# A change to a kernel

A Trainium2 kernel in raw Bass. Each change is traced through the code before it is run; then its result is given, and at the end why.

## The inputs

From the reference program:

~~~python
D_MODEL = 2048
BATCH = 1
SEQ = 256
DEPTH = 1
N_HEADS = 16
Q_LORA_RANK = 512
KV_LORA_RANK = 512
QK_NOPE_DIM = 128
QK_ROPE_DIM = 64
V_HEAD_DIM = 128
ROPE_THETA = 10000.0
ATTN_WIDTH = N_HEADS * V_HEAD_DIM
Q_BLOCK = 128
POOL_WIDTH = D_MODEL // 2
POOL_WINDOWS = (2, 4, 8, 16)
POOL_GROUPS = len(POOL_WINDOWS)
POOL_GROUP_DIM = POOL_WIDTH // POOL_GROUPS
N_MEM = 256
MEM_HEADS = 4
MEM_HEAD_DIM = D_MODEL // MEM_HEADS
D_FF = 5632
CONV_WIDTH = 3
EPS = 1e-6
IN_SIZES = (Q_LORA_RANK, KV_LORA_RANK, QK_ROPE_DIM, POOL_WIDTH, D_MODEL, D_MODEL)
D_IN = Q_LORA_RANK + KV_LORA_RANK + QK_ROPE_DIM + POOL_WIDTH + 2 * D_MODEL
kernel_name = "hybrid_mla_pool_memxattn_convffn"
_drawn_inputs = setup_inputs
def setup_inputs(seed: int = 0) -> dict:
    key = jax.random.key(seed)
    ks = iter(jax.random.split(key, 40))
    L = DEPTH
    def w(shape, fan_in):
        return jax.random.normal(next(ks), shape, jnp.float32) * fan_in ** -0.5
    def gain(shape):
        return 1.0 + 0.05 * jax.random.normal(next(ks), shape, jnp.float32)
    x = jax.random.normal(next(ks), (BATCH, SEQ, D_MODEL), jnp.float32)
    mem = jax.random.normal(next(ks), (BATCH, N_MEM, D_MODEL), jnp.float32)
    offset = jax.random.randint(next(ks), (BATCH, 1), 0, 4096, jnp.int32)
    positions = (offset + jnp.arange(SEQ, dtype=jnp.int32)[None, :]).astype(jnp.int32)
    return {
        "x": x,
        "mem": mem,
        "positions": positions,
        "g_mix_pre": gain((L, D_MODEL)),
        "w_in": w((L, D_MODEL, D_IN), D_MODEL),
        "g_q_a": gain((L, Q_LORA_RANK)),
        "w_q_b": w((L, Q_LORA_RANK, N_HEADS * (QK_NOPE_DIM + QK_ROPE_DIM)), Q_LORA_RANK),
        "g_kv_a": gain((L, KV_LORA_RANK)),
        "w_kv_b": w((L, KV_LORA_RANK, N_HEADS * (QK_NOPE_DIM + V_HEAD_DIM)), KV_LORA_RANK),
        "w_attn_br": w((L, ATTN_WIDTH, D_MODEL), ATTN_WIDTH),
        "w_pool_grp": w((L, POOL_GROUPS, POOL_GROUP_DIM, POOL_GROUP_DIM), POOL_GROUP_DIM),
        "pool_scale": gain((L, POOL_WIDTH)),
        "w_pool_br": w((L, POOL_WIDTH, D_MODEL), POOL_WIDTH),
        "w_mix_out": w((L, D_MODEL, D_MODEL), D_MODEL),
        "g_mix_post": gain((L, D_MODEL)),
        "g_mem_pre": gain((L, D_MODEL)),
        "g_mem_kv": gain((L, D_MODEL)),
        "w_mem_q": w((L, D_MODEL, D_MODEL), D_MODEL),
        "w_mem_kv": w((L, D_MODEL, 2 * D_MODEL), D_MODEL),
        "w_mem_o": w((L, D_MODEL, D_MODEL), D_MODEL),
        "g_mem_post": gain((L, D_MODEL)),
        "g_ffn_pre": gain((L, D_MODEL)),
        "w_ffn_in": w((L, D_MODEL, 2 * D_FF), D_MODEL),
        "conv_w": w((L, CONV_WIDTH, 2 * D_FF), CONV_WIDTH),
        "conv_b": 0.01 * jax.random.normal(next(ks), (L, 2 * D_FF), jnp.float32),
        "w_ffn_out": w((L, D_FF, D_MODEL), D_FF),
        "g_ffn_post": gain((L, D_MODEL)),
    }
def setup_inputs(seed=0):
    import zlib
    import numpy as np
    out = dict(_drawn_inputs(seed))
    spreads = {}
    factors = {'g_q_a': 7.245, 'g_kv_a': 4.976, 'conv_b': 7.934, 'pool_scale': 7.794}
    for name, (base, spread) in spreads.items():
        noise = np.random.default_rng([zlib.crc32(name.encode()), seed]).standard_normal(out[name].shape)
        drawn = base * np.exp(spread * noise) if base else spread * noise
        out[name] = __import__('jax').numpy.asarray(drawn.astype(out[name].dtype))
    for name, factor in factors.items():
        out[name] = (out[name] * factor).astype(out[name].dtype)
    return out
~~~

## The kernel

This version passes the check below. Parts that the changes do not touch are left out, as marked.

~~~python
from contextlib import ExitStack
import numpy as np
import concourse.bass as bass
from concourse import mybir
ALU = mybir.AluOpType
ACT = mybir.ActivationFunctionType
AX = mybir.AxisListType
F32 = mybir.dt.float32
F32R = mybir.dt.float32r
I32 = mybir.dt.int32
P = 128
NEG = -1.0e30
# ... lines 13 to 15 left out
RAW_SLOTS = 4
AHEAD = 4
# ... lines 18 to 22 left out
def hybrid_layer(nc, a, out, x3_spill):
    S, D = a["x"].shape[1:]
    TT = S // P
# ... lines 26 to 33 left out
    DFF = a["w_ffn_out"].shape[1]
    KF = DFF // P
    NC = 512
    ND = D // NC
    NF = DFF // NC
    QPAIR = 2 * (NOPE + ROPE)
    SCALE = float((NOPE + ROPE) ** -0.5)
    MHD = D // 4
# ... lines 42 to 46 left out
    V_YP = V_GRP + 4
    V_ATT = V_YP + ND * KP // 2
    V_YA = V_ATT + NH // 2 * 12
    V_MIX = V_YA + ND * 8
    V_MKV = V_MIX + ND * 8
    V_MQ = V_MKV + 2 * ND * 8
# ... lines 53 to 59 stand in the diff
    U_MKV = U_MIX + ND
    U_MQ = U_MKV + 2 * ND
    U_MO = U_MQ + ND
    U_FIN = U_MO + ND
    U_FOUT = U_FIN + 1
    T_X, T_Q, T_C, T_D, T_Y, T_O = 0, 8, 10, 12, 16, 20
# ... lines 66 to 73 left out
    N_X, N_Q, N_C, N_MEM, N_Y1, N_X2, N_Y2, N_X3, N_Y3 = range(9)
# ... lines 75 to 77 left out
    def rows(name):
        return a[name][0].rearrange("(k p) n -> p k n", p=P)
# ... lines 80 to 87 left out
    def sb(scope, name, shape, dt=F32):
        return scope.enter_context(nc.sbuf_tensor(name, shape, dt))
    def sem(name):
        return ctx.enter_context(nc.semaphore(name))
    raw = sb(ctx, "raw", [P, RAW_SLOTS, 2, 2 * NC])
    whi = sb(ctx, "whi", [P, AHEAD, 2 * NC], F32R)
    wlo = sb(ctx, "wlo", [P, AHEAD, 2 * NC], F32R)
# ... lines 95 to 98 left out
    part = sb(ctx, "part", [P, 9, TT, 4])
# ... lines 100 to 102 left out
    rstd = sb(ctx, "rstd", [P, 9, TT])
# ... lines 104 to 146 left out
    pairs.close()
    mix.close()
    memp = ExitStack()
    memk = sb(memp, "memk", [P, KD, S])
    memv = sb(memp, "memv", [P, TT, D])
    kch = sb(memp, "kch", [P, TT, NC])
    mmax = sb(memp, "mmax", [P, TT])
    mnmax = sb(memp, "mnmax", [P, TT])
    msum = sb(memp, "msum", [P, TT])
    mrsum = sb(memp, "mrsum", [P, TT])
    memp.close()
# ... lines 158 to 173 stand in the diff
    gpost3 = asum[:, :, :, :].rearrange("p m j s -> p (m j s)")
    a_sb = asum[:, 0, :, :].rearrange("p j s -> p (j s)").rearrange("p (t n) -> p t n", t=TT)
    ones = cu[:, 0, 0:P]
    rdiag = cu[:, 1, :].rearrange("p (t s) -> p t s", t=TT)
    mq_sb = bufY[:, :, 0:NC]
    mv_sb = bufY[:, :, NC:2 * NC]
# ... lines 180 to 182 left out
    psum = ctx.enter_context(nc.psum_tensor("bank", [P, 8, 512], F32))
    bank = [psum[:, i, :] for i in range(8)]
    acc = bank[0:2]
    tr = bank[2:4]
# ... lines 187 to 189 left out
    FIRST = ((0, 4), (2, 6))
    w_loaded = [sem(f"w_loaded{s}") for s in range(RAW_SLOTS)]
    hi_done, lo_done, w_used = sem("hi_done"), sem("lo_done"), sem("w_used")
    acc0_ready = sem("acc0_ready")
    acc_out = [sem("acc0_out"), sem("acc1_out")]
    t_filled, t_hi, t_out = sem("t_filled"), sem("t_hi"), sem("t_out")
    at_filled, at_out = sem("at_filled"), sem("at_out")
    x_in = [sem(f"x_in{q}") for q in range(ND)]
    gm_in, g_in, c_in, pos_in = sem("gm_in"), sem("g_in"), sem("c_in"), sem("pos_in")
    ident_ok, consts_ok, pm_ok, pm_step = sem("ident_ok"), sem("consts_ok"), sem("pm_ok"), sem("pm_step")
    part_zero = sem("part_zero")
    sq_done, sum_done, var_done, std_done, rstd_done = (sem(n) for n in (
        "sq_done", "sum_done", "var_done", "std_done", "rstd_done"))
    rope_step, trig_ok, abs_ok, rope_ok, ang_ok = (sem(n) for n in (
        "rope_step", "trig_ok", "abs_ok", "rope_ok", "ang_ok"))
    s_filled, s_max, s_nmax, s_exp, s_rsum, s_norm = (sem(n) for n in (
        "s_filled", "s_max", "s_nmax", "s_exp", "s_rsum", "s_norm"))
    mp_ok, kpe_zero, kpe_copied = sem("mp_ok"), sem("kpe_zero"), sem("kpe_copied")
    mrg_mul, mrg_ok = sem("mrg_mul"), sem("mrg_ok")
    mem_in, x_again, gpost_in = sem("mem_in"), sem("x_again"), sem("gpost_in")
    y_gained, res_done = sem("y_gained"), sem("res_done")
    mv_ok, m_filled, m_max, m_nmax, m_exp, m_rsum, m_norm = (sem(n) for n in (
        "mv_ok", "m_filled", "m_max", "m_nmax", "m_exp", "m_rsum", "m_norm"))
    mpT_filled, mpT_out = sem("mpT_filled"), sem("mpT_out")
    spill, x3_in, stored = sem("spill"), sem("x3_in"), sem("stored")
    ga_filled, conv_step, gconv, uconv, gelu_ok, f_mul, f_hi, f_lo = (sem(n) for n in (
# ... lines 216 to 221 stand in the diff
        return 8 + X3_ORDER.index((j, t)) + 1
    def normed(n, t=TT - 1):
        return n + 1 + (t if n in (N_Y2, N_Y3) else 0) + (1 if n > N_Y2 else 0)
    def filled(f):
        return f + 1 if isinstance(f, int) and f < T_Y else f + 1 - 4
    def width(v):
        if V_KPE <= v < V_GRP:
# ... lines 229 to 236 stand in the diff
    def kpe_halves(v):
        both = whi[:, v % AHEAD, 0:8 * ROPE].rearrange("p (k n) -> p k n", n=2 * ROPE)
        src = raw[:, (v // 2) % RAW_SLOTS, v % 2, 0:4 * ROPE].rearrange("p (k n) -> p k n", n=ROPE)
        return both[:, :, 0:ROPE], both[:, :, ROPE:2 * ROPE], src
    SQ = {}
    count = 0
# ... lines 243 to 248 stand in the diff
        def load(c, cs, src, n, kts=4):
            s = cs % RAW_SLOTS
            if not (isinstance(c, int) and c < RAW_SLOTS):
                sp.wait_ge(lo_done, 2 * c - 2 * RAW_SLOTS + 2)
            if n == NC:
                dst = raw[:, s, :, :].rearrange("p u (k n) -> p (u k) n", n=n)[:, 0:kts, :]
                sp.dma_start(dst, src).then_inc(w_loaded[s], 32)
            else:
                per = kts // 2
                for h in range(2):
                    dst = raw[:, s, h, 0:per * n].rearrange("p (k n) -> p k n", n=n)
                    sp.dma_start(dst, src[:, h * per:(h + 1) * per, :]).then_inc(w_loaded[s], 16)
        def x_quarter(q):
            sp.dma_start(bufX[:, :, q * NC:(q + 1) * NC], tok[:, :, q * NC:(q + 1) * NC]).then_inc(x_in[q], 16)
# ... lines 263 to 269 left out
        for name, row, k in (("g_mem_pre", G_MEM, KD), ("g_mem_kv", G_MEMKV, KD), ("g_ffn_pre", G_FFN, KD),
                             ("g_q_a", G_Q, KL), ("g_kv_a", G_KV, KL), ("pool_scale", G_POOL, KP)):
            sp.dma_start(grow[row:row + k, :], a[name][0].rearrange("(k p) -> k p", p=P)).then_inc(g_in, 16)
        sp.dma_start(crow[:, 0:3, :], a["conv_w"][0].rearrange("c (f p) -> f c p", p=P)).then_inc(c_in, 16)
        sp.dma_start(crow[:, 3, :], a["conv_b"][0].rearrange("(f p) -> f p", p=P)).then_inc(c_in, 16)
# ... lines 275 to 283 left out
        with sp.Fori(0, ND // 2) as i:
            for m in range(2):
                for j in range(2):
                    load(V_YP // 2 + 4 * i + 2 * m + j, 2 * m + j,
                         rows("w_pool_br")[:, 4 * j:4 * j + 4, bass.ds(i * 2 * NC + m * NC, NC)], NC)
        with sp.Fori(0, NH // 4) as i:
            for m in range(2):
                c = V_ATT // 2 + 12 * i + 6 * m
                load(c, 6 * m, w_qb[:, :, bass.ds(i * 2 * QPAIR + m * QPAIR, QPAIR)], QPAIR)
                load(c + 1, 6 * m + 1, w_kvb[:, :, bass.ds(i * 2 * NC + m * NC, NC)], NC)
                for j in range(4):
                    load(c + 2 + j, 6 * m + 2 + j,
                         w_in[:, 4 * j:4 * j + 4, bass.ds(i * NC + (C_GA, C_GP)[m], NC)], NC)
        for name, v, n in (("w_attn_br", V_YA, ND), ("w_mix_out", V_MIX, ND), ("w_mem_kv", V_MKV, 2 * ND),
                           ("w_mem_q", V_MQ, ND), ("w_mem_o", V_MO, ND)):
            with sp.Fori(0, n) as i:
                column(v // 2 + 4 * i, rows(name), i * NC)
# ... lines 301 to 312 stand in the diff
            sp.dma_start(outtok[:, t, o], y3[:, t, o]).then_inc(stored, 16)
        sp.wait_ge(stored, 16 * 8)
    @block.gpsimd
    def _(pool):
        pool.memset(ident[:, :], 0.0).then_inc(pm_step, 1)
# ... lines 318 to 321 left out
        for j in range(HALF):
            last = pool.memset(invf[:, j:j + 1], float(freq[j]))
        last.then_inc(consts_ok, 1)
        pool.memset(kpe[:, :, :], 0.0).then_inc(kpe_zero, 1)
        for g, w in enumerate(WINDOWS):
            pool.memset(pm1[:, g, :], 1.0 / w)
            last = pool.memset(pm0[:, g, w - 1:S], 1.0 / w)
            for t in range(w - 1):
                last = pool.memset(pm0[:, g, t:t + 1], 1.0 / (t + 1))
        last.then_inc(pm_step, 1)
        pool.wait_ge(pm_step, 2)
        n = 2
        for g, w in enumerate(WINDOWS):
            for pm, queries in ((pm0, S), (pm1, P)):
# ... lines 336 to 343 left out
                pool.tensor_tensor(pm[:, g, 0:P], pm[:, g, 0:P], ident[:, :], ALU.subtract).then_inc(pm_ok, 1)
        pool.memset(mask[:, :], 0.0).then_inc(mp_ok, 1)
        pool.wait_ge(mp_ok, 1)
        for b in (0, 2):
            last = pool.affine_select(out=mask[:, b * P:(b + 1) * P], in_=mask[:, b * P:(b + 1) * P],
                                      compare_op=ALU.is_ge, fill=NEG, base=0, pattern=[[-1, P]],
                                      channel_multiplier=1)
            last.then_inc(consts_ok, 1)
        with pool.Fori(0, ND) as i:
            for t in range(TT):
                pool.wait_ge(acc_out[t], U_ATT + 6 * i + 6)
                ya = bufY[:, t, bass.ds(i * NC, NC)]
                pool.tensor_tensor(ya, ya, gp_sb[:, t, :], ALU.mult).then_inc(mp_ok, 1)
        def post(n, y, gain, k, cols=ND):
            pool.wait_ge(gpost_in, 16 * (k + 1))
            for j in range(cols):
                for t in range(TT):
                    pool.wait_ge(sq_done, SQ[n] + 2 * j + t + 1)
                    ya = y[:, t, j * NC:(j + 1) * NC]
# ... lines 363 to 371 left out
    def _(pe):
        def half(t, vs, lhs, kts, n, u, first, last):
            s = vs % AHEAD
            if first and not (isinstance(u, int) and u == 0):
                pe.wait_ge(acc_out[t], u)
            for kk, k in enumerate(kts):
                hi, lo = lhs(0, k)[:, t * P:(t + 1) * P], lhs(1, k)[:, t * P:(t + 1) * P]
                wh, wl = whi[:, s, kk * n:(kk + 1) * n], wlo[:, s, kk * n:(kk + 1) * n]
                f, l = first and kk == 0, last and kk == len(kts) - 1
                pe.matmul(acc[t][:, 0:n], hi, wh, start=f, stop=False)
                pe.matmul(acc[t][:, 0:n], hi, wl, start=False, stop=False)
                mm = pe.matmul(acc[t][:, 0:n], lo, wh, start=False, stop=l)
            return mm
        def unit(v, vs, lhs, kts, n, u, first, last):
            pe.wait_ge(lo_done, v + 1)
            mm = half(0, vs, lhs, kts, n, u, first, last)
            if last:
                mm.then_inc(acc0_ready, 1)
            half(1, vs, lhs, kts, n, u, first, last).then_inc(w_used, 1)
# ... lines 391 to 485 left out
        for g in range(4):
# ... lines 487 to 491 left out
            for j in range(2):
                dst = four[g][:, j * S:(j + 1) * S]
                for c in range(2):
                    o = c * 2 * P + j * P
                    wh, wl = whi[:, s, o:o + P], wlo[:, s, o:o + P]
# ... lines 497 to 516 left out
        with pe.Fori(0, NH // 4) as i:
            for m in range(2):
                v, u, f = V_ATT + 24 * i + 12 * m, U_ATT + 6 * i + 3 * m, A_PAIR + 10 * i + 5 * m
                pair, fs = 2 * i + m, A_PAIR + 5 * m
                for k in range(12):
# ... lines 522 to 546 left out
                    if k in (7, 8):
                        h = k - 7
                        pe.wait_ge(at_out, f + 3)
                        for t in range(TT):
                            w = (t + 1) * P
                            dst = sc[h][:, t * P:t * P + w]
# ... lines 553 to 563 left out
                    if k == 11:
                        pe.wait_ge(at_out, f + 5)
                        t_wait(T_O + pair)
                        for h in range(2):
                            vcol = slice((2 * h + 1) * P, (2 * h + 2) * P)
                            dst = tr[(T_O + m) % 2]
# ... lines 570 to 722 left out
        def turned(v, vs, m, k):
            pe.wait_ge(lo_done, v + 1)
            s = vs % AHEAD
            for kk in range(2):
                kt = 2 * k + kk
                for j in range(4):
                    dst = bank[FIRST[m][j // 2] + j % 2]
# ... lines 730 to 734 left out
            mm.then_inc(w_used, 1)
        def ffn_turn(i, first):
            for k in range(4 if first else 0, 16):
# ... lines 738 to 741 left out
                else:
                    if not first and k == 0:
                        pe.wait_ge(gconv, 2 * i)
                    if not first and k == 8:
                        pe.wait_ge(uconv, 2 * i)
# ... lines 747 to 753 left out
        for t in range(TT):
            for k in range(4):
                if t == 0:
                    pe.wait_ge(lo_done, V_FIN + k + 1)
                if k % 2 == 0:
                    pe.wait_ge(t_out, T_X3 + 2 * t + k // 2 + 1)
                mm = half(t, k, lhsA, (2 * k, 2 * k + 1), NC, U_FIN, k == 0, False)
                if t == 1:
                    mm.then_inc(w_used, 1)
                if (t, k) in X3_FILL:
                    x3_fill(X3_FILL.index((t, k)) + 2)
                if t == 1 and k == 0:
                    x3_fill(4)
                    x3_fill(5)
        ffn_turn(0, True)
# ... lines 769 to 796 stand in the diff
        def hi(v, vs):
            if isinstance(v, int) and v >= N_UNITS:
                return
            c = (vs // 2) % RAW_SLOTS
            turn = v // 8 if isinstance(v, int) else None
            act.wait_ge(w_loaded[c], 32 * (turn + 1))
            if v >= AHEAD:
                act.wait_ge(w_used, v - AHEAD + 1)
            if isinstance(v, int) and V_KPE <= v < V_GRP:
                his, _, src = kpe_halves(v)
                act.activation(his, src, ACT.Copy).then_inc(hi_done, 1)
                return
            w = width(v)
            act.activation(whi[:, vs % AHEAD, 0:w], raw[:, c, vs % 2, 0:w], ACT.Copy).then_inc(hi_done, 1)
        def hi_at(base, i, per, k):
            ks = base + k + AHEAD
            c = (ks // 2) % RAW_SLOTS
            if isinstance(i, int):
                v = ks + per * i
                if v < N_UNITS:
                    hi(v, v)
                return
            act.wait_ge(w_loaded[c], 32 * (ks // 8 + 1) + i * (4 * per))
            act.wait_ge(w_used, base + k + 1 + i * per)
            w = width(ks)
            act.activation(whi[:, ks % AHEAD, 0:w], raw[:, c, ks % 2, 0:w], ACT.Copy).then_inc(hi_done, 1)
        def evac(u, v, dst, n=None, width=NC, func=ACT.Copy):
            if n is not None:
                act.wait_ge(rstd_done, normed(n))
            for t in range(TT):
                if t == 0:
                    act.wait_ge(acc0_ready, u + 1)
                else:
                    act.wait_ge(w_used, v + 1)
                scale = 1.0 if n is None else rstd[:, n, t:t + 1]
                act.activation(dst[t], acc[t][:, 0:width], func, scale=scale).then_inc(acc_out[t], 1)
        def square(n, k, src, dst=None):
# ... lines 834 to 836 left out
            act.activation(sc[0][:, :], src, ACT.Square,
                           accum_out=part[:, n, t, j:j + 1] if dst is None else dst).then_inc(sq_done, 1)
# ... lines 839 to 841 left out
        def square_of(n, t):
            act.wait_ge(sq_done, SQ[n] + 6 + t)
            act.activation(sc[0][:, :], acc[t][:, :], ACT.Square,
                           accum_out=part[:, n, t, ND - 1:ND]).then_inc(sq_done, 1)
        def root_of(n, t):
            act.wait_ge(var_done, normed(n, t))
            act.activation(std[:, n, t:t + 1], var[:, n, t:t + 1], ACT.Sqrt).then_inc(std_done, 1)
        def t_split(f, fs, dst, scale=None, ready=None, banks=tr, gains=gcol):
# ... lines 850 to 856 left out
        def at_copy(f, fs, dst, width=512, parts=P):
# ... lines 858 to 933 left out
        with act.Fori(0, NH // 4) as i:
            for m in range(2):
                v, u, f = V_ATT + 24 * i + 12 * m, U_ATT + 6 * i + 3 * m, A_PAIR + 10 * i + 5 * m
                pair, fs = 2 * i + m, A_PAIR + 5 * m
                for k in range(12):
# ... lines 939 to 954 left out
                    if k in (8, 9):
                        h = k - 8
                        act.wait_ge(s_nmax, 2 * pair + h + 1)
                        for t in range(TT):
                            pr = prob[:, h, t * P:(2 * t + 1) * P]
                            act.activation(pr, pr, ACT.Exp, bias=nmax[:, h, t:t + 1], scale=SCALE,
                                           accum_out=ssum[:, h, t:t + 1]).then_inc(s_exp, 1)
# ... lines 962 to 973 left out
        def branch_out(u, n, v, dst, y):
            for t in range(TT):
                if t == 0:
                    act.wait_ge(acc0_ready, u + n + 1)
                else:
                    act.wait_ge(w_used, v + 1)
                act.activation(dst[t], acc[t][:, :], ACT.Copy).then_inc(acc_out[t], 1)
                act.wait_ge(acc_out[t], u + n + 1)
                act.wait_ge(sq_done, SQ[y] + 2 * n + t)
                act.activation(sc[0][:, :], dst[t], ACT.Square,
                               accum_out=part[:, y, t, bass.ds(n, 1)]).then_inc(sq_done, 1)
        def prewarm(n):
            act.activation(warm[:, :], var[:, n, :], ACT.Sqrt)
        def column(base, u, n, dst, norm, job, y=None):
# ... lines 988 to 994 left out
        def chunk(buf, n):
            return [buf[:, t, bass.ds(n * NC, NC)] for t in range(TT)]
# ... lines 997 to 1012 left out
        column(V_MIX, U_MIX, 0, chunk(bufY, 0), None, mem_squares, y=N_Y1)
# ... lines 1014 to 1019 left out
        column(V_MIX, U_MIX, 1, chunk(bufY, 1), None, mem_split, y=N_Y1)
# ... lines 1021 to 1075 left out
        column(V_MO, U_MO, 0, chunk(bufY, 0), None, last_head, y=N_Y2)
# ... lines 1077 to 1086 left out
        def x3_square(i):
# ... lines 1088 to 1090 left out
            act.activation(sc[0][:, :], bufX[:, t, j * NC:(j + 1) * NC], ACT.Square,
                           accum_out=part[:, N_X3, t, j:j + 1]).then_inc(sq_done, 1)
# ... lines 1093 to 1115 left out
        def up_hi(i, b):
            act.wait_ge(f_mul, 2 * i + b + 1)
            act.activation(gT[:, 0, bass.ds(4 * i + 2 * b, 2), :], cu[:, 2 * b:2 * b + 2, :],
                           ACT.Copy).then_inc(f_hi, 1)
        def ffn_turn(i, first):
            for k in range(16):
# ... lines 1122 to 1126 left out
                elif k % 8 == 7:
                    m = k // 8
                    act.wait_ge(w_used, V_FIN + 16 * i + k + 1)
                    if not first:
                        act.wait_ge((gconv, uconv)[m], 2 * i)
                    for b in range(2):
                        act.activation(asum[:, m, 2 * b:2 * b + 2, :],
                                       psum[:, FIRST[m][b]:FIRST[m][b] + 2, 0:S], ACT.Copy).then_inc(half_out, 1)
# ... lines 1135 to 1137 left out
                if first and k == 9:
                    act.wait_ge(r_filled, 1)
                    act.activation(rtok[:, :], acc[0][:, 0:S], ACT.Copy).then_inc(r_out, 1)
                if first and k == 6:
                    act.wait_ge(res_done, 16)
                    act.dma_start(x3_spill.rearrange("(t p) d -> p t d", p=P), bufX[:, :, :]).then_inc(spill, 16)
                if first and k in (2, 3):
                    x3_square(k + 2)
                if first and k == 4:
                    x3_square(6)
                    x3_square(7)
                if not first and k in (3, 6):
                    up_hi(i - 1, k // 4)
                if k == 13:
                    act.wait_ge(gconv, 2 * i + 2)
                    g = cg[:, :, :].rearrange("p f s -> p (f s)")
                    act.activation(g, g, ACT.Gelu_apprx_tanh).then_inc(gelu_ok, 1)
        ffn_turn(0, True)
# ... lines 1156 to 1186 stand in the diff
            c, w = (vs // 2) % RAW_SLOTS, width(vs)
            dve.wait_ge(hi_done, v + 1)
            if isinstance(v, int) and V_KPE <= v < V_GRP:
                his, los, src = kpe_halves(v)
                dve.tensor_tensor(los, src, f32(his), ALU.subtract).then_inc(lo_done, 1)
                return
            dve.tensor_tensor(wlo[:, vs % AHEAD, 0:w], raw[:, c, vs % 2, 0:w], f32(whi[:, vs % AHEAD, 0:w]),
                              ALU.subtract).then_inc(lo_done, 1)
        def lo_at(base, i, per, k):
            v = base + k + AHEAD + i * per
            if isinstance(v, int) and v >= N_UNITS:
                return
            lo(v, base + k + AHEAD if not isinstance(v, int) else v)
# ... lines 1200 to 1211 left out
        def norm(n, parts, width=D):
            dve.wait_ge(sq_done, SQ[n] + parts)
            dve.tensor_reduce(ssq[:, n, :], part[:, n, :, :], AX.X, ALU.add).then_inc(sum_done, 1)
            dve.wait_ge(sum_done, normed(n))
            dve.tensor_scalar(var[:, n, :], ssq[:, n, :], 1.0 / width, EPS, ALU.mult, ALU.add).then_inc(var_done, 1)
            dve.wait_ge(std_done, normed(n))
            dve.reciprocal(rstd[:, n, :], std[:, n, :]).then_inc(rstd_done, 1)
        def variance_of(n, t):
            o = slice(t, t + 1)
            dve.wait_ge(sq_done, SQ[n] + 6 + t + 1)
            dve.tensor_reduce(ssq[:, n, o], part[:, n, o, :], AX.X, ALU.add).then_inc(sum_done, 1)
            dve.wait_ge(sum_done, normed(n, t))
            dve.tensor_scalar(var[:, n, o], ssq[:, n, o], 1.0 / D, EPS, ALU.mult, ALU.add).then_inc(var_done, 1)
# ... lines 1225 to 1229 left out
        def last_gain(t, y, gain):
            o = slice((ND - 1) * NC, ND * NC)
            dve.tensor_tensor(y[:, t, o], acc[t][:, :], gain[:, o], ALU.mult).then_inc(acc_out[t], 1)
# ... lines 1233 to 1237 left out
        def rotate(xs, ys, first_step, rotations):
            if not isinstance(rotations, int):
                dve.wait_ge(rope_ok, rotations)
            for h, x in enumerate(xs):
# ... lines 1242 to 1246 left out
                last = dve.tensor_tensor(rope_part(h, 1), x1, sinT[:, :, :], ALU.mult)
            last.then_inc(rope_step, 1)
            dve.wait_ge(rope_step, first_step + 1)
            for h, y in enumerate(ys):
                y1, y2 = y[:, :, 0:HALF], y[:, :, HALF:ROPE]
                dve.tensor_tensor(y1, y1, rope_part(h, 0), ALU.subtract)
                last = dve.tensor_tensor(y2, y2, rope_part(h, 1), ALU.add)
# ... lines 1254 to 1479 left out
        def conv(src, dst, col, first_step, done):
# ... lines 1481 to 1488 left out
            for j, (x, y, w) in enumerate(tile):
                dve.wait_ge(conv_step, first_step + j + 3)
                last = dve.scalar_tensor_tensor(out=y[:, 2:S], in0=x[:, 0:S - 2], scalar=w[0], in1=y[:, 2:S],
# ... lines 1492 to 1513 left out
        def up_job(i, k):
            if k in (0, 3):
                halves(i, 1, k // 3)
            if k in (1, 4):
                up_conv(i, k // 3)
            if k in (5, 7):
                up_lo(i, k // 2 - 2)
# ... lines 1521 to 1526 left out
        def r_diag():
            dve.wait_ge(rstd_done, normed(N_X3))
            dve.memset(ones, 1.0).then_inc(rdiag_ok, 1)
            for t in range(TT):
                last = dve.tensor_scalar(rdiag[:, t, :], ident[:, :], rstd[:, N_X3, t:t + 1], None, ALU.mult)
            last.then_inc(rdiag_ok, 1)
        def ffn_turn(i, first):
            for k in range(16):
# ... lines 1535 to 1542 left out
                lo_at(V_FIN, i, 16, k)
                if first and k == 7:
                    r_diag()
                if first and k in (9, 11):
                    b = k // 2 - 4
                    dve.wait_ge(ga_filled, b + 1)
                    conv([sc[b][:, j * S:(j + 1) * S] for j in range(2)], cg[:, 2 * b:2 * b + 2, :], 2 * b, 4 * b,
                         gconv)
                if not first:
                    up_job(i - 1, k)
                    gate_job(i, k)
        ffn_turn(0, True)
# ... lines 1555 to 1584 stand in the diff
    ctx.close()
_INS = ["x", "mem", "positions", "g_mix_pre", "w_in", "g_q_a", "w_q_b", "g_kv_a", "w_kv_b", "w_attn_br",
        "w_pool_grp", "pool_scale", "w_pool_br", "w_mix_out", "g_mix_post", "g_mem_pre", "g_mem_kv", "w_mem_q",
        "w_mem_kv", "w_mem_o", "g_mem_post", "g_ffn_pre", "w_ffn_in", "conv_w", "conv_b", "w_ffn_out", "g_ffn_post"]
def kernel(**inputs):
    import concourse.bacc as _bacc
# ... lines 1591 to 1593 left out
    for name in _INS:
        v = np.ascontiguousarray(inputs[name])
        arrays[f"in_{name}"] = v
        aps[name] = nc.dram_tensor(f"in_{name}", v.shape, mybir.dt.from_np(v.dtype), kind="ExternalInput").ap()
    shape = inputs["x"].shape
    out = nc.dram_tensor("out_x", shape, F32, kind="ExternalOutput").ap()
    spill = nc.dram_tensor("x3_spill", shape[1:], F32, kind="Internal").ap()
# ... lines 1601 to 1603 left out
~~~

## The check

Each version is built for the chip and then run in the instruction-level simulator with its race detector on. The run must end, and the outputs must be finite and agree with the reference within bounds. A version can fail by a data race, a semaphore race, a deadlock, NaN or inf, wrong values, a read of memory that it has not written, or a refusal by the build. The simulator fills memory that was never written with NaN and refuses most reads of bytes that still belong to an earlier tile.

## Change 1, to the kernel above

~~~diff
--- before.py
+++ after.py
@@ -53,7 +53,24 @@
     V_MO = V_MQ + ND * 8
     V_FIN = V_MO + ND * 8
     V_FOUT = V_FIN + 2 * NF * 8
-    N_UNITS = V_FOUT + ND * 24
+    G0, G1 = 3, 4
+    FORMS = ("w11", "w22", "f4", "w21", "f5", "f6", "f7")
+    BRINGS = {"w11": "w11", "w22": "w22", "f4": "w12", "w21": "w21"}
+    SUMS = ("f4", "f5", "f6", "f7")
+    SUM_LEAD = 6
+    def pair_units(p, groups, kinds):
+        forms = iter([(p, g, f) for g in range(groups) for f in FORMS])
+        plain = iter([(p, k, c) for c in range(2) for k in range(2 * groups, KF // 2)])
+        return [next(forms if kind == "F" else plain) for kind in kinds]
+    EACH = "FsFFsFsFFsF"
+    PAIR0 = pair_units(0, G0, "s" * 16 + EACH * G0 + "s" * 4)
+    PAIR1 = pair_units(1, G1, "s" * 4 + EACH * G1 + "s" * 8)
+    FOUT = PAIR0 + PAIR1
+    NU = len(FOUT)
+    START = (0, len(PAIR0), NU)
+    FORM_END = [max(n for n in range(START[p], START[p + 1]) if FOUT[n][2] in FORMS) for p in range(2)]
+    LEFT_END = [max(n for n in range(START[p], START[p + 1]) if FOUT[n][2] == 0) for p in range(2)]
+    N_UNITS = V_FOUT + NU
     U_LAT, U_POOLIN, U_KPE, U_YP, U_ATT = 0, 2, 4, 5, 9
     U_YA = U_ATT + 3 * NH // 2
     U_MIX = U_YA + ND
@@ -158,16 +175,32 @@
     mixmem.close()
     ffn = ExitStack()
     gT = sb(ffn, "gT", [P, 2, KF, S], F32R)
+    rtok = sb(ffn, "rtok", [P, S])
+    dump = sb(ffn, "dump", [P, NC])
     asum = sb(ffn, "asum", [P, 2, 4, S])
-    rtok = sb(ffn, "rtok", [P, S])
     cg = sb(ffn, "cg", [P, 4, S])
     cu = sb(ffn, "cu", [P, 4, S])
     ffn.close()
     life_a.close()
     tail = ExitStack()
     y3 = sb(tail, "y3", [P, TT, D])
-    x3 = sb(tail, "x3", [P, TT, D])
+    last_in = ExitStack()
+    x3 = sb(last_in, "x3", [P, TT, D])
+    last_in.close()
+    xs12 = sb(tail, "xs12", [P, 2, 2, 2 * G1, P], F32R)
+    sb(tail, "gT_stays", [P, 2, KF, S], F32R)
+    sb(tail, "rtok_stays", [P, S])
+    sb(tail, "dump_stays", [P, NC])
+    xs34 = sb(tail, "xs34", [P, 2, 2, 2 * G1, P], F32R)
     tail.close()
+    sums = ExitStack()
+    sb(sums, "y3_stays", [P, TT, D])
+    xf12 = sb(sums, "xf12", [P, 2, 2, 2 * G1, P])
+    sb(sums, "gT_still", [P, 2, KF, S], F32R)
+    sb(sums, "rtok_still", [P, S])
+    sb(sums, "dump_still", [P, NC])
+    xf34 = sb(sums, "xf34", [P, 2, 2, 2 * G1, P])
+    sums.close()
     ccol = cols[:, 0:8 * KF].rearrange("p (c f) -> p c f", c=4)
     gcol = cols[:, 8 * KF:8 * KF + NG]
     gpost = memv[:, 0, :]
@@ -216,6 +249,9 @@
         "ga_filled", "conv_step", "gconv", "uconv", "gelu_ok", "f_mul", "f_hi", "f_lo"))
     half_out, sum_step, rdiag_ok, r_filled, r_out = (sem(n) for n in (
         "half_out", "sum_step", "rdiag_ok", "r_filled", "r_out"))
+    b_loaded = [sem(f"b_loaded{h}") for h in range(2 * RAW_SLOTS)]
+    f_added, xs_step, xs_full, xs_hi, xs_lo, q_copied, y_step = (sem(n) for n in (
+        "f_added", "xs_step", "xs_full", "xs_hi", "xs_lo", "q_copied", "y_step"))
     X3_ORDER = ((0, 0), (1, 0), (0, 1), (1, 1), (2, 0), (2, 1), (3, 0), (3, 1))
     X3_FILL = ((0, 2), (0, 3))
     def x3_at(j, t):
@@ -229,8 +265,6 @@
             return 4 * ROPE
         if V_GRP <= v < V_YP:
             return 4 * P
-        if v >= V_FOUT and (v - V_FOUT) % 6 == 1:
-            return NC
         return 2 * NC
     def f32(ap):
         return ap.bitcast(F32)
@@ -243,6 +277,44 @@
     for n, parts in ((N_X, 8), (N_Q, 2), (N_C, 2), (N_MEM, 8), (N_Y1, 8), (N_X2, 8), (N_Y2, 8), (N_X3, 8), (N_Y3, 8)):
         SQ[n] = count
         count += parts
+    XF = (xf12[:, 0], xf12[:, 1], xf34[:, 0], xf34[:, 1])
+    XS = (xs12[:, 0], xs12[:, 1], xs34[:, 0], xs34[:, 1])
+    B11, B21, B12, B22, Q1, Q6, Q5, Q7 = 0, 1, 4, 5, 2, 3, 6, 7
+    SUM_OF = {(u[0], u[1], u[2]): n for n, u in enumerate(sorted(
+        (u for u in FOUT if u[2] in SUMS), key=FOUT.index))}
+    def released(b):
+        p, g, f = b
+        if f == "w11":
+            return "added", SUM_OF[p, g, "f7"] + 1
+        if f == "w22":
+            return "added", SUM_OF[p, g, "f6"] + 1
+        return "low", V_FOUT + FOUT.index((p, g, {"w12": "f5", "w21": "f7"}.get(f, f))) + 1
+    def released_at(b):
+        kind, n = released(b)
+        return n - V_FOUT - 1 if kind == "low" else FOUT.index(next(u for u in SUM_OF if SUM_OF[u] == n - 1)) - 2
+    BLOCKS = []
+    for n, u in enumerate(FOUT):
+        if n >= 4 and u[2] not in FORMS:
+            BLOCKS.append((n, u))
+        elif u[2] in BRINGS:
+            BLOCKS.append((n - 2 * (u[2] == "f4"), (u[0], u[1], BRINGS[u[2]])))
+    BLOCKS = [b for _, b in sorted(BLOCKS, key=lambda nb: nb[0])]
+    holds = list(range(4)) + [4 - 8, 5 - 8, 6 - 8, 7 - 8]
+    loads = [0] * (2 * RAW_SLOTS)
+    HOME, LANDED, FREE = {}, {}, {}
+    for b in BLOCKS:
+        h = min(range(2 * RAW_SLOTS), key=lambda i: holds[i] if isinstance(holds[i], int) else released_at(holds[i]))
+        FREE[b] = ("low", V_FOUT + holds[h] + 1) if isinstance(holds[h], int) else released(holds[h])
+        holds[h] = b
+        loads[h] += 1
+        HOME[b], LANDED[b] = h, 16 * loads[h]
+    for n in range(4):
+        HOME[FOUT[n]] = n
+    def rawb(b):
+        return raw[:, HOME[b] // 2, HOME[b] % 2, :]
+    def form_at(u):
+        p, g, f = u
+        return rawb((p, g, {"f4": "w11", "f6": "w11", "f5": "w12", "f7": "w21"}.get(f, f)))
     block = ctx.enter_context(nc.Block())
     @block.sync
     def _(sp):
@@ -301,12 +373,25 @@
         with sp.Fori(0, NF) as i:
             for m in range(2):
                 column(V_FIN // 2 + 8 * i + 4 * m, rows("w_ffn_in"), i * NC + m * DFF)
-        with sp.Fori(0, ND) as i:
-            k = 0
-            for j in range(12):
-                kts = (3, 4, 4)[j % 3]
-                load(V_FOUT // 2 + 12 * i + j, j, rows("w_ffn_out")[:, k:k + kts, bass.ds(i * NC, NC)], NC, kts)
-                k += kts
+        w_out = rows("w_ffn_out")
+        for j in range(2):
+            k = 2 * FOUT[2 * j][1]
+            load(V_FOUT // 2 + j, j, w_out[:, k:k + 4, 0:NC], NC)
+        def block_load(b):
+            p, g, f = b
+            if f == 0 or f == 1:
+                k, c = 2 * g, 2 * p + f
+            else:
+                k, c = 4 * g + 2 * (f in ("w21", "w22")), 2 * p + (f in ("w12", "w22"))
+            kind, n = FREE[b]
+            if kind == "low":
+                sp.wait_ge(lo_done, n)
+            else:
+                sp.wait_ge(f_added, n)
+            sp.dma_start(rawb(b).rearrange("p (k n) -> p k n", n=NC),
+                         w_out[:, k:k + 2, c * NC:(c + 1) * NC]).then_inc(b_loaded[HOME[b]], 16)
+        for b in BLOCKS:
+            block_load(b)
         for i, q in enumerate((0, 2, 4, 6, 1, 3, 5, 7)):
             t, o = q % 2, slice(q // 2 * NC, (q // 2 + 1) * NC)
             sp.wait_ge(res_done, 16 + i + 1)
@@ -769,28 +854,76 @@
         pe.wait_ge(r_out, 1)
         with pe.Fori(1, NF) as i:
             ffn_turn(i, False)
-        def lhsG(h, k):
-            return gT[:, h, k, :]
-        def fout(n, first, units=24):
-            k0 = 0
-            for k in range(units):
-                kc = (2, 1, 2, 2, 2, 2)[k % 6]
-                if first and k0 <= 4 * (NF - 1) < k0 + kc:
+        def split3(dst, hi, lo, v, kk, first, last):
+            wh, wl = whi[:, v % AHEAD, kk * NC:(kk + 1) * NC], wlo[:, v % AHEAD, kk * NC:(kk + 1) * NC]
+            pe.matmul(dst, hi, wh, start=first, stop=False)
+            pe.matmul(dst, hi, wl, start=False, stop=False)
+            return pe.matmul(dst, lo, wh, start=False, stop=last)
+        def plain(n, t, opens, closes):
+            p, kp, c = FOUT[n]
+            dst = bank[((B11, B12), (B21, B22))[t][c]]
+            for kk in range(2):
+                hi, lo = (gT[:, h, 2 * kp + kk, t * P:(t + 1) * P] for h in range(2))
+                mm = split3(dst, hi, lo, V_FOUT + n, kk, opens and kk == 0, closes and kk == 1)
+            return mm
+        def formed(n, opens, closes):
+            p, g, f = FOUT[n]
+            dst = bank[{"w11": Q1, "w21": B11, "w22": B12, "f7": B21, "f4": Q5, "f6": Q6, "f5": Q7}[f]]
+            for kk in range(2):
+                if f == "w11":
+                    hi, lo = (gT[:, h, 4 * g + kk, 0:P] for h in range(2))
+                elif f == "w21":
+                    hi, lo = (gT[:, h, 4 * g + 2 + kk, 0:P] for h in range(2))
+                elif f == "f7":
+                    hi, lo = (gT[:, h, 4 * g + 2 + kk, P:S] for h in range(2))
+                else:
+                    x = XS[{"f4": 0, "f6": 1, "f5": 2, "w22": 3}[f]]
+                    hi, lo = (x[:, h, 2 * g + kk, :] for h in range(2))
+                mm = split3(dst, hi, lo, V_FOUT + n, kk, opens and kk == 0, closes and kk == 1)
+            return mm
+        def banks_of(n):
+            p, g, f = FOUT[n]
+            if f in (0, 1):
+                return ((B11, B21), (B12, B22))[f]
+            return ({"w11": Q1, "w21": B11, "w22": B12, "f7": B21, "f4": Q5, "f6": Q6, "f5": Q7}[f],)
+        FREED = {Q6: 1, Q7: 3, Q5: 4, B11: 5, B21: 6, B12: 7, B22: 8}
+        def fout(p, to):
+            span = range(START[p], START[p + 1])
+            begin = {b: min(n for n in span if b in banks_of(n)) for b in range(8)}
+            end = {b: max(n for n in span if b in banks_of(n)) for b in range(8)}
+            for n in range(START[p], to):
+                pe.wait_ge(lo_done, V_FOUT + n + 1)
+                if FOUT[n] == (0, (KF - 4) // 2, 0):
                     pe.wait_ge(f_lo, 2 * NF)
-                unit(V_FOUT + 24 * n + k, k, lhsG, range(k0, k0 + kc), NC, U_FOUT + n, k == 0, k == 23)
-                k0 += kc
+                if FOUT[n] == (0, 0, "w11"):
+                    pe.wait_ge(uconv, 2 * NF)
+                if FOUT[n] == (0, 0, "w22"):
+                    pe.wait_ge(xs_lo, 4)
+                if FOUT[n] == (1, G0, "w22"):
+                    pe.wait_ge(xs_lo, 8)
+                for b in banks_of(n):
+                    if p == 1 and begin[b] == n:
+                        if b == Q1:
+                            pe.wait_ge(q_copied, 1)
+                        else:
+                            pe.wait_ge(y_step, FREED[b])
+                if FOUT[n][2] in FORMS:
+                    b = banks_of(n)[0]
+                    formed(n, begin[b] == n, end[b] == n).then_inc(w_used, 1)
+                else:
+                    for t, b in enumerate(banks_of(n)):
+                        mm = plain(n, t, begin[b] == n, end[b] == n)
+                    mm.then_inc(w_used, 1)
         pe.wait_ge(f_lo, 2 * NF - 2)
         pe.wait_ge(gconv, 2 * NF)
-        fout(0, True)
-        with pe.Fori(1, ND - 1) as n:
-            fout(n, False)
-        fout(ND - 1, False, 20)
-        for k in range(20, 24):
-            pe.wait_ge(lo_done, V_FOUT + 24 * (ND - 1) + k + 1)
-            mm = half(0, k, lhsG, (KF - 48 + 2 * k, KF - 47 + 2 * k), NC, U_FOUT + ND - 1, False, k == 23)
+        fout(0, START[1])
+        fout(1, NU - 4)
+        for n in range(NU - 4, NU):
+            pe.wait_ge(lo_done, V_FOUT + n + 1)
+            mm = plain(n, 0, False, n == NU - 1)
         mm.then_inc(acc0_ready, 1)
-        for k in range(20, 24):
-            mm = half(1, k, lhsG, (KF - 48 + 2 * k, KF - 47 + 2 * k), NC, U_FOUT + ND - 1, False, k == 23)
+        for n in range(NU - 4, NU):
+            mm = plain(n, 1, False, n == NU - 1)
         mm.then_inc(w_used, 4)
     @block.scalar
     def _(act):
@@ -1156,31 +1289,56 @@
         act.wait_ge(spill, 16)
         with act.Fori(1, NF) as i:
             ffn_turn(i, False)
-        def fout(n, first):
-            for k in range(24):
-                if k == 23:
-                    branch_out(U_FOUT, n, V_FOUT + 24 * n + 23, chunk(y3, n), N_Y3)
-                hi_at(V_FOUT, n, 24, k)
-                if first and k == 0:
-                    act.wait_ge(w_used, V_FOUT)
-                    act.dma_start(x3[:, :, :], x3_spill.rearrange("(t p) d -> p t d", p=P)).then_inc(x3_in, 16)
-                if first and k in (3, 6):
-                    up_hi(NF - 1, k // 4)
-                if first and k == 8:
-                    act.wait_ge(uconv, 2 * NF)
-                    act.dma_start(gpost3, a["g_ffn_post"].broadcast_to([P, D])).then_inc(gpost_in, 16)
-        fout(0, True)
-        with act.Fori(1, ND - 1) as n:
-            fout(n, False)
-        for k in range(20):
-            hi_at(V_FOUT, ND - 1, 24, k)
+        def f_hi_of(n):
+            act.wait_ge(w_used, V_FOUT + n - AHEAD + 1)
+            u = FOUT[n]
+            if u[2] in SUMS:
+                act.wait_ge(f_added, SUM_OF[u] + 1)
+            else:
+                act.wait_ge(b_loaded[HOME[u]], LANDED[u])
+            act.activation(whi[:, n % AHEAD, :], form_at(u), ACT.Copy).then_inc(hi_done, 1)
+        def xs_split(f, j0, j1, nth):
+            act.wait_ge(xs_full, nth)
+            act.activation(XS[f][:, 0, j0:j1, :], XF[f][:, 1, j0:j1, :], ACT.Copy).then_inc(xs_hi, 1)
+        def y_square(j, t, ready):
+            act.wait_ge(y_step, ready)
+            act.wait_ge(sq_done, SQ[N_Y3] + 2 * j + t)
+            act.activation(dump[:, :], y3[:, t, j * NC:(j + 1) * NC], ACT.Square,
+                           accum_out=part[:, N_Y3, t, j:j + 1]).then_inc(sq_done, 1)
+        def q_copy(p):
+            act.wait_ge(w_used, V_FOUT + FORM_END[p] + 1)
+            act.activation(y3[:, 0, 2 * p * NC:(2 * p + 1) * NC], bank[Q1], ACT.Copy).then_inc(q_copied, 1)
+        for n in range(NU):
+            if n + AHEAD < NU:
+                f_hi_of(n + AHEAD)
+            if n in (3, 6):
+                up_hi(NF - 1, n // 4)
+            if n in (11, 12, 14, 15):
+                i = (11, 12, 14, 15).index(n)
+                xs_split((0, 2, 1, 3)[i], 0, 2 * G0, i + 1)
+            if n == FORM_END[0] + 1:
+                q_copy(0)
+            if n == START[1] - 1:
+                y_square(0, 0, 5)
+                y_square(0, 1, 6)
+            if n - START[1] in (3, 4, 5, 6):
+                i = n - START[1] - 3
+                xs_split((0, 2, 1, 3)[i], 2 * G0, 2 * G1, 5 + i)
+            if n == START[1] + 2:
+                y_square(1, 0, 7)
+                y_square(1, 1, 8)
+            if n == FORM_END[1] + 1:
+                act.wait_ge(w_used, V_FOUT + FORM_END[1] + 1)
+                act.dma_start(gpost3, a["g_ffn_post"].broadcast_to([P, D])).then_inc(gpost_in, 16)
+                act.dma_start(x3[:, :, :], x3_spill.rearrange("(t p) d -> p t d", p=P)).then_inc(x3_in, 16)
+                q_copy(1)
+            if n == FORM_END[1] + 4:
+                y_square(2, 0, 8 + 5)
+                y_square(2, 1, 8 + 6)
         prewarm(N_X3)
-        act.wait_ge(acc0_ready, U_FOUT + ND)
-        square_of(N_Y3, 0)
-        root_of(N_Y3, 0)
-        act.wait_ge(w_used, V_FOUT + 24 * ND)
-        square_of(N_Y3, 1)
-        root_of(N_Y3, 1)
+        for t in range(TT):
+            y_square(ND - 1, t, 8 + 7 + t)
+            root_of(N_Y3, t)
     @block.vector
     def _(dve):
         def lo(v, vs):
@@ -1555,30 +1713,137 @@
         dve.wait_ge(r_out, 1)
         with dve.Fori(1, NF) as i:
             ffn_turn(i, False)
-        def fout(n, first):
-            for k in range(24):
-                if not (isinstance(n, int) and n == ND - 1 and k >= 20):
-                    lo_at(V_FOUT, n, 24, k)
-                if first:
-                    up_job(NF - 1, k)
-        fout(0, True)
-        with dve.Fori(1, ND - 1) as n:
-            fout(n, False)
-        for k in range(20):
-            lo_at(V_FOUT, ND - 1, 24, k)
+        def f_lo_of(n):
+            dve.wait_ge(hi_done, V_FOUT + n + 1)
+            dve.tensor_tensor(wlo[:, n % AHEAD, :], form_at(FOUT[n]), f32(whi[:, n % AHEAD, :]),
+                              ALU.subtract).then_inc(lo_done, 1)
+        def f_add(n):
+            p, g, f = FOUT[n]
+            w11, w12, w21, w22 = (rawb((p, g, b)) for b in ("w11", "w12", "w21", "w22"))
+            if f == "f4":
+                dve.wait_ge(b_loaded[HOME[p, g, "w12"]], LANDED[p, g, "w12"])
+                op = dve.tensor_tensor(w11, w11, w12, ALU.add)
+            elif f == "f5":
+                op = dve.tensor_tensor(w12, w12, w22, ALU.add)
+            elif f == "f6":
+                op = dve.tensor_tensor(w11, w11, w22, ALU.add)
+            else:
+                dve.wait_ge(f_added, SUM_OF[p, g, "f6"] + 1)
+                op = dve.tensor_tensor(w21, w21, w11, ALU.add)
+            op.then_inc(f_added, 1)
+        def xs_make(i0, i1, n, batch):
+            def x(h, a_, t):
+                return f32(gT[:, h, 4 * i0:4 * i1, t * P:(t + 1) * P]).rearrange(
+                    "p (i a k) s -> p a i k s", a=2, k=2)[:, a_]
+            def s_(f, h):
+                return XF[f][:, h, 2 * i0:2 * i1, :].rearrange("p (i k) s -> p i k s", k=2)
+            done = 6 * batch
+            if n == 0:
+                dve.wait_ge(w_used, V_FOUT)
+                dve.tensor_tensor(s_(0, 1), x(0, 0, 1), x(0, 1, 1), ALU.subtract)
+                dve.tensor_tensor(s_(0, 0), x(1, 0, 1), x(1, 1, 1), ALU.subtract).then_inc(xs_step, 1)
+            elif n == 1:
+                dve.tensor_tensor(s_(2, 1), x(0, 0, 0), x(0, 0, 1), ALU.subtract)
+                dve.tensor_tensor(s_(2, 0), x(1, 0, 0), x(1, 0, 1), ALU.subtract).then_inc(xs_step, 1)
+            elif n == 2:
+                dve.wait_ge(xs_step, done + 1)
+                dve.tensor_tensor(s_(0, 1), s_(0, 1), s_(0, 0), ALU.add).then_inc(xs_full, 1)
+                dve.wait_ge(xs_step, done + 2)
+                dve.tensor_tensor(s_(2, 1), s_(2, 1), s_(2, 0), ALU.add).then_inc(xs_full, 1)
+            elif n == 3:
+                dve.wait_ge(xs_full, 4 * batch + 1)
+                dve.tensor_tensor(s_(1, 1), s_(0, 1), x(0, 0, 0), ALU.subtract).then_inc(xs_step, 1)
+            elif n == 4:
+                dve.wait_ge(xs_step, done + 3)
+                dve.tensor_tensor(s_(1, 1), s_(1, 1), x(1, 0, 0), ALU.subtract).then_inc(xs_full, 1)
+            elif n == 5:
+                dve.wait_ge(xs_full, 4 * batch + 3)
+                dve.tensor_tensor(s_(3, 1), s_(1, 1), x(0, 1, 0), ALU.add).then_inc(xs_step, 1)
+            elif n == 6:
+                dve.wait_ge(xs_step, done + 4)
+                dve.tensor_tensor(s_(3, 1), s_(3, 1), x(1, 1, 0), ALU.add).then_inc(xs_full, 1)
+            else:
+                f = (0, 2, 1, 3)[n - 7]
+                dve.wait_ge(xs_hi, 4 * batch + n - 6)
+                xs = XS[f][:, :, 2 * i0:2 * i1, :]
+                dve.tensor_tensor(xs[:, 1], XF[f][:, 1, 2 * i0:2 * i1, :], f32(xs[:, 0]), ALU.subtract).then_inc(xs_lo, 1)
+        def combine(p, n):
+            ya, yb = (y3[:, t, 2 * p * NC:(2 * p + 1) * NC] for t in range(TT))
+            yc, ye = (y3[:, t, (2 * p + 1) * NC:(2 * p + 2) * NC] for t in range(TT))
+            if n == 1:
+                dve.wait_ge(q_copied, p + 1)
+                op = dve.tensor_tensor(ye, bank[Q6], ya, ALU.add)
+            elif n == 2:
+                dve.wait_ge(y_step, 8 * p + 1)
+                op = dve.tensor_tensor(yc, bank[Q5], ye, ALU.subtract)
+            elif n == 3:
+                op = dve.tensor_tensor(yb, bank[Q7], ye, ALU.add)
+            elif n == 4:
+                dve.wait_ge(y_step, 8 * p + 3)
+                op = dve.tensor_tensor(ye, bank[Q5], yb, ALU.subtract)
+            elif n == 5:
+                dve.wait_ge(w_used, V_FOUT + max(LEFT_END[p], FORM_END[p]) + 1)
+                op = dve.tensor_tensor(ya, bank[B11], ya, ALU.add)
+            elif n == 6:
+                op = dve.tensor_tensor(yb, bank[B21], yb, ALU.add)
+            elif n == 7:
+                if p == 0:
+                    dve.wait_ge(w_used, V_FOUT + START[1])
+                else:
+                    dve.wait_ge(acc0_ready, U_FOUT + 1)
+                op = dve.tensor_tensor(yc, bank[B12], yc, ALU.add)
+            else:
+                dve.wait_ge(w_used, V_FOUT + START[p + 1])
+                dve.wait_ge(y_step, 8 * p + 4)
+                op = dve.tensor_tensor(ye, bank[B22], ye, ALU.add)
+            op.then_inc(y_step, 1)
+        for n in range(4, SUM_LEAD):
+            if FOUT[n][2] in SUMS:
+                f_add(n)
+        for n in range(NU):
+            if n + AHEAD < NU:
+                f_lo_of(n + AHEAD)
+            if n + SUM_LEAD < NU and FOUT[n + SUM_LEAD][2] in SUMS:
+                f_add(n + SUM_LEAD)
+            if n < 8:
+                up_job(NF - 1, n)
+            elif n < 15:
+                xs_make(0, G0, n - 8, 0)
+            if n in (12, 13, 15, 16):
+                xs_make(0, G0, 7 + (12, 13, 15, 16).index(n), 0)
+            if n in (FORM_END[0] + 2, FORM_END[0] + 3):
+                for i in range(3):
+                    combine(0, 3 * (n - FORM_END[0] - 2) + i + 1)
+            if n == START[1]:
+                combine(0, 7)
+                combine(0, 8)
+                xs_make(G0, G1, 0, 1)
+                xs_make(G0, G1, 1, 1)
+            if START[1] < n <= START[1] + 5:
+                xs_make(G0, G1, n - START[1] + 1, 1)
+            if START[1] + 3 < n <= START[1] + 7:
+                xs_make(G0, G1, n - START[1] + 3, 1)
+            if n in (FORM_END[1] + 2, FORM_END[1] + 3):
+                for i in range(3):
+                    combine(1, 3 * (n - FORM_END[1] - 2) + i + 1)
         dve.wait_ge(gpost_in, 16 * 3)
         dve.wait_ge(x3_in, 16)
+        def out_gain(t):
+            o = slice((ND - 1) * NC, ND * NC)
+            dve.wait_ge(y_step, 8 + 7 + t)
+            dve.tensor_tensor(bank[(B12, B22)[t]], y3[:, t, o], gpost3[:, o], ALU.mult).then_inc(acc_out[t], 1)
         def out_residual(j, t):
             if j < ND - 1:
                 residual(N_Y3, 2 * j + t, y3, x3, y3, 14)
                 return
             o = slice(j * NC, (j + 1) * NC)
-            dve.wait_ge(acc_out[t], U_FOUT + ND)
-            dve.scalar_tensor_tensor(out=y3[:, t, o], in0=y3[:, t, o], scalar=rstd[:, N_Y3, t:t + 1],
+            dve.wait_ge(acc_out[t], U_FOUT + 1)
+            dve.scalar_tensor_tensor(out=y3[:, t, o], in0=bank[(B12, B22)[t]], scalar=rstd[:, N_Y3, t:t + 1],
                                      in1=x3[:, t, o], op0=ALU.mult, op1=ALU.add).then_inc(res_done, 1)
         for t in range(TT):
+            combine(1, 7 + t)
+            out_gain(t)
             variance_of(N_Y3, t)
-            last_gain(t, y3, gpost3)
             rstd_of(N_Y3, t)
             for j in range(ND):
                 out_residual(j, t)
~~~

### Trace

**1. Diff hunks in order.**
- Constants: `pair_units`, `FOUT`, `START`, `FORM_END`, `LEFT_END` and a new `N_UNITS`.
- SBUF: `rtok` moves, `dump` is new, `x3` is rescoped, and `xs12`, `xs34`, `xf12`, `xf34` are laid over each other.
- Semaphores: `b_loaded[8]`, `f_added`, `xs_step`, `xs_full`, `xs_hi`, `xs_lo`, `q_copied`, `y_step`.
- `width` loses its output-projection case.
- Tables: `XF`, `XS`, bank names, `released`, `BLOCKS`, `HOME`, `LANDED`, `FREE`.
- SP: two `load` calls, then `block_load` per half slot of `raw`.
- PE: `plain`, `formed` and `fout(p, to)` over all 8 banks.
- ACT: `f_hi_of`, `xs_split`, `y_square`, `q_copy`.
- DVE: `f_lo_of`, `f_add`, `xs_make`, `combine`, `out_gain`.

**2. Unit counts.** KF = 5632/128 = 44. `EACH` has 7 F and 4 s. PAIR0 has 16+12+4 = 32 s, and plain units number 2·(22−6) = 32. Its length is 53. PAIR1 has 4+16+8 = 28 s against 2·(22−8) = 28, so its length is 56. NU = 109 and START = (0, 53, 109). FORM_END = [48, 100] and LEFT_END[0] = 15. The iterators match the kinds exactly.

**3. Is the seven-product algebra right?** With A[t][a] the activations, S0 = A21−A22, S1 = S0−A11, S2 = A11−A21 and S3 = S1+A12. `yc` = B12+Q5−Q6−Q1 = S3·W22 + A11·W12 − S1·W22 = A11·W12 + A12·W22, as needed. `yb` before B21 is A21·W11 − A22(W11+W12+W22). Adding A22·f7 gives A21·W11 + A22·W21. `ye` comes to A21·W12 + A22·W22. The values agree.

**4. Overlays.** gT is 2·44·256·4 = 90112 B. `asum`, `cg` and `cu` add to 8192+4096+4096 = 16384 B, exactly xs34 (2·2·8·128·4). y3 and xs12 take 32768 B before `gT_stays`. The size of `life_a` is left out, so its equality with 32768 is not visible. `dump` adds 2048 B, and the full SBUF total cannot be formed from the printed lines.

**5. Does a half slot get overwritten early?** In a group starting at b the forms sit at w11 b, w22 b+2, f4 b+3, w21 b+5, f5 b+7, f6 b+8, f7 b+10. `f_add` for f4 runs at DVE iteration b−3, after `f_lo_of(b)` at b−4, which waited `hi_done`. So ACT's read of w11 is finished, and DVE's own was issued before the add. f7's add runs at b+4 after `f_lo_of(b+8)`, so w11's release by `f_added` covers f6's two readers. w22 is freed after f6's add, its last reader. w12 and w21 are freed by the lo of f5 and f7. These release points all follow the last reads.

**6. Can the loads starve DVE?** For b = 16, the halves hold plain units 8 to 15. w11 takes unit 8's half, s17 unit 9's, w12 unit 10's, w22 unit 11's. f4's add at iteration 13 comes after lo 17, so lo 10 has long been signalled. In steady state the eight blocks of a group replace the previous eight, released at b+1 to b+10 and needed from b+11. No cycle arises here.

**7. First `xs` batch, DVE n = 8 to 16.** `xs_make(0, G0, n - 8, 0)` has `done = 6 * batch` = 0. Call 0 ends in one `.then_inc(xs_step, 1)` on its second op only, giving 1. Call 1 gives 2. Call 2 waits for 1 and 2 and raises `xs_full` to 2. Call 3 gives `xs_step` 3. Call 4 waits for 3 and raises `xs_full` to 3. Call 5 gives `xs_step` 4. Call 6 waits for 4 and raises `xs_full` to 4. ACT splits at 11, 12, 14, 15, after each `xs_full`. DVE writes the low parts at 12, 13, 15, 16, after the reads at 11 and 13. PE's `xs_lo` ≥ 4 at unit 18 is met: DVE iteration 16 needs hi 20, which needs only unit 16 used. Batch 0 completes with `xs_step` = 4.

**8. End of pair 0.** ACT copies Q1 at n = 49, after `w_used` counts unit 48. `combine` 1 to 6 run at DVE n = 50 and 51, raising `y_step` to 6, with banks B11 and B21 complete by unit 48. PE unit 53 waits `y_step` 5 and 6, both available. At DVE n = 53, `f_lo_of(57)` needs unit 53 used, which needs nothing later from DVE. `combine(0, 7)` and `combine(0, 8)` follow `w_used` V_FOUT+53. PE writes and DVE reads of one bank stay separated by these waits, and DVE gets past n = 53.

**9. Second `xs` batch.** At n = 53, `xs_make(G0, G1, 0, 1)` raises `xs_step` from 4 to 5 and call 1 raises it to 6. At n = 54, `xs_make(G0, G1, n - START[1] + 1, 1)` is call 2, where `done` = 6:

`dve.wait_ge(xs_step, done + 1)`

That asks for 7. Is there another increment? The unprinted lines belong to the unchanged kernel, and the name is introduced by this diff. Its only increments are the single ones in calls 0, 1, 3 and 5: four per batch, not six. The next one is call 3 at n = 55, behind this wait on the same in-order engine. DVE therefore waits for 7 with the semaphore at 6.

**10. What stops with it.** `f_lo_of(58)` at n = 54 is the last lo issued. PE stops at unit 59 on `lo_done`. ACT can issue hi up to the `AHEAD` limit and then waits on `w_used` or `xs_full` 5. `sp` waits for `res_done`. No engine outside DVE increments `xs_step`, so nothing frees it.

**11. Remaining tail.** `out_gain` writes fp32 into PSUM banks B12 and B22 from two SBUF inputs, legal for VectorE at 4 bytes; the Trainium skill's PSUM page allows that write. gpost3 and x3 are loaded after `w_used` for FORM_END[1], past the last reader of XS. None of this is reached.

**12. Weighing.** Overlay sizes and the SBUF total rest partly on unseen lines, with nothing printed against them. The missing `xs_step` increments are certain on every schedule, because one engine waits on its own later instruction. The forecast is a hang in the second batch, at DVE unit iteration 54, found by the simulator stopping.

Verdict before the run: it deadlocks (chance of passing: 3 in 100).

### Result

The version deadlocked.

~~~text
DeadlockException: Deadlock detected!
simulate(): machine quiescent with 18 timeline(s) still parked — deadlock:
  core 0 I-10482: parked on SemWait { wait: SyncWait { sync_type: semaphore, id: 188, ant_name: Some("xs_step"), wait_mode: sem_ge_imm, wait_value: Some(7), wait_reg: None }, receive_overhead_ns: 7 }
  core 0 I-1109: parked on SemWait { wait: SyncWait { sync_type: semaphore, id: 151, ant_name: Some("gpost_in"), wait_mode: sem_ge_imm, wait_value: Some(48), wait_reg: None }, receive_overhead_ns: 8 }
  core 0 I-5661: parked on SemWait { wait: SyncWait { sync_type: semaphore, id: 105, ant_name: Some("lo_done"), wait_mode: sem_ge_imm, wait_value: Some(580), wait_reg: None }, receive_overhead_ns: 12 }
[cut]
~~~

## Trying a fix

Step 9 found this fault. I-10482 is its `xs_step` wait for 7, `done + 1` with `done = 6 * batch` in the second batch. The other printed waits follow from it. Calls 0, 1, 3 and 5 give four increments per batch, so the base must be four.

~~~diff
--- before.py
+++ after.py
@@ -1738,5 +1738,5 @@
             def s_(f, h):
                 return XF[f][:, h, 2 * i0:2 * i1, :].rearrange("p (i k) s -> p i k s", k=2)
-            done = 6 * batch
+            done = 4 * batch
             if n == 0:
                 dve.wait_ge(w_used, V_FOUT)
~~~

In the second batch the waits become 5, 6, 7 and 8, each met by the earlier call that wrote the operand; the first batch stays unchanged. The `xs_full`, `xs_hi` and `xs_lo` counts already use four per batch. No memory or semaphore is added. The remaining risk is a fault beyond unit iteration 54, which has not run yet: the second combination, the tail's PSUM gain, or left-out lines. The printed waits there appear consistent. Chance of passing: 88 in 100.

The patched version passed the check.

The run confirms that `done = 4 * batch` removes the deadlock and that the later iterations, the second combination and the tail finish within bounds; the patched version was not run on a chip. The patch cures the fault: each wait follows the increment it needs. It adds no extra order and gives up no part of the change. The printed code shows no other place with this slip.

## Why change 1 failed

The rule follows from the code: a wait can be met only if its increments come from something not queued behind it on the same in-order engine. Before the change neither `xs_make` nor its semaphore existed, so these lines needed no per-batch offset. By the same code a chip would hang too: the Trainium skill's page "Debugging Trainium Hangs" lists unsatisfiable semaphore waits among the usual causes (not run).

The trace in hindsight. Steps 7 and 9 decided it, and both hold.

One statement in step 10 is false: "`sp` waits for `res_done`". That wait comes after every `block_load`, and blocks for late units wait on `lo_done` or `f_added` values that come only after the stop. SP is therefore still inside the block loads.

Step 10 also leaves ACT between two waits. At n = 56 `w_used` already covers unit 56, so ACT likely stops in `xs_split` on `xs_full` 5.

Step 4 leaves the `life_a` size and the SBUF total open because lines are left out. The patched version passed the check with the same layout and the same load order as in step 6, which settles both for the checker.

To carry over. When a helper with cumulative semaphore waits is called for a second batch, count the increments one batch really makes and compare that with the per-batch offset. The first batch, with offset zero, cannot show a wrong multiplier.
